# A change to a kernel

A Trainium2 kernel in raw Bass. Each change is traced through the code before it is run; then its result is given, and at the end why.

## The inputs

From the reference program:

~~~python
D_MODEL = 1024
BATCH = 1
SEQ = 1024
DEPTH = 1
CHUNK = 64
NORM_EPS = 1e-6
MIX_WIDTH = D_MODEL
POOL_WIDTH = MIX_WIDTH // 2
POOL_WINDOWS = (2, 4, 8, 16)
POOL_GROUPS = len(POOL_WINDOWS)
POOL_GROUP_DIM = POOL_WIDTH // POOL_GROUPS
GDN_HEAD_DIM = 128
GDN_WIDTH = MIX_WIDTH - POOL_WIDTH
GDN_HEADS = GDN_WIDTH // GDN_HEAD_DIM
CONV_WIDTH = 4
SPLIT_POINTS = (POOL_WIDTH, POOL_WIDTH + GDN_WIDTH, POOL_WIDTH + 2 * GDN_WIDTH, POOL_WIDTH + 3 * GDN_WIDTH, POOL_WIDTH + 4 * GDN_WIDTH, POOL_WIDTH + 4 * GDN_WIDTH + GDN_HEADS)
IN_PROJ_COLS = POOL_WIDTH + 4 * GDN_WIDTH + 2 * GDN_HEADS
PEER_HEADS = 8
PEER_N_KEYS = 128
PEER_N_EXPERTS = PEER_N_KEYS * PEER_N_KEYS
PEER_QUERY_DIM = 256
PEER_HALF = PEER_QUERY_DIM // 2
PEER_TOPK = 16
PEER_TOKEN_BLOCK = 128
kernel_name = "hybrid_pool_gdn_peer_block"
~~~

The reference program's inputs, by name, type and shape:

~~~text
x: float32 [1, 1024, 1024]
norm_mix_gain: float32 [1, 1024]
w_in: float32 [1, 1024, 2568]
conv_w: float32 [1, 4, 1536]
a_log: float32 [1, 4]
dt_bias: float32 [1, 4]
gdn_out_gain: float32 [1, 128]
w_pool: float32 [1, 4, 128, 128]
b_pool: float32 [1, 4, 128]
pool_scale: float32 [1, 512]
w_out: float32 [1, 1024, 1024]
norm_ffn_gain: float32 [1, 1024]
peer_w_query: float32 [1, 1024, 2048]
peer_sub_keys_1: float32 [1, 8, 128, 128]
peer_sub_keys_2: float32 [1, 8, 128, 128]
peer_expert_u: float32 [1, 16384, 1024]
peer_expert_v: float32 [1, 16384, 1024]
norm_final_gain: float32 [1024]
~~~

## The kernel

This version passes the check below. Parts that the changes do not touch are left out, as marked.

~~~python
from contextlib import ExitStack, contextmanager
import numpy as np
import concourse.bass as bass
from concourse import mybir
P = 128
SEQ, DM = 1024, 1024
TILES = SEQ // P
DB = DM // P
CHUNK = 64
HALF = 512
HEADS = 4
HD = 128
# ... lines 13 to 16 left out
PHEADS, NKEYS, TOPK = 8, 128, 16
QD = 2 * P
PICKS = PHEADS * TOPK
LEVELS = (2, 4, 8, 16, 32)
RING = 8
# ... lines 22 to 37 left out
class Chain:
    def __init__(self, engine, sem):
        self.engine, self.sem, self.base, self.n = engine, sem, 0, 0
    def mark(self, instruction):
        self.n += 1
        instruction.then_inc(self.sem, 1)
    def settle(self):
        self.engine.wait_ge(self.sem, self.base + self.n)
    def link(self, instruction):
        self.mark(instruction)
        self.settle()
# ... lines 49 to 70 left out
    cols = [j == i, np.broadcast_to(np.arange(TOPK), (P, TOPK)), (j % CHUNK) == i[:, :CHUNK], np.ones((P, P)), level, same & (j <= i), same & (j > i)]
    for w in POOL_WINDOWS:
        cols.append(np.broadcast_to(1.0 / np.minimum(np.arange(PAD) + 1, w), (P, PAD)))
    return np.concatenate([c.astype(np.float32) for c in cols], axis=1)
# ... lines 75 to 77 left out
def build(nc, a, out):
    F32, I32, U32 = mybir.dt.float32, mybir.dt.int32, mybir.dt.uint32
    ALU, ACT, AX = mybir.AluOpType, mybir.ActivationFunctionType, mybir.AxisListType
    PE, V, A, G = nc.tensor, nc.vector, nc.scalar, nc.gpsimd
    ds = bass.ds
    top = ExitStack()
    def sb(name, cols, dtype=F32):
        return top.enter_context(nc.sbuf_tensor(name, [P, cols], dtype))[:, :]
    def sem(name):
        return top.enter_context(nc.semaphore(name))
# ... lines 88 to 91 left out
    def over_cols(ap, cols=P):
        return ap.unsqueeze(2).to_broadcast([ap.shape[0], ap.shape[1], cols])
    with top:
        bank = [top.enter_context(nc.psum_tensor(f"bank{n}", [P, HALF], F32))[:, :] for n in range(8)]
        vc = Chain(V, sem("vector_chain"))
# ... lines 97 to 101 left out
        eps_col = sb("eps_col", 1)
        late = sb("late", 2 * 8 * DM)
        ring_mem = sb("ring_mem", RING * 2 * DM + EXTRA)
        work = sb("work", WORK)
        w_out = x_all
        w_score = late
        FS, PW = FRONT * P, PASS * P
# ... lines 109 to 126 left out
        causal, after = masks[:, 0:P], masks[:, P:2 * P]
# ... lines 128 to 142 left out
        wc_in = [sem(f"wc_in{n}") for n in range(4)]
        x_in = [sem(f"x_in{n}") for n in range(TILES - 2)]
        x_first_in, x_second_in, eps_set, const_in, wz_in, small_in, gains_in = (
            sem(n) for n in ("x_first_in", "x_second_in", "eps_set", "const_in", "wz_in", "small_in", "gains_in"))
        sq_made, ms_made, root_made, rstd_made = (sem(n) for n in ("sumsq_made", "mean_made", "root_made", "rstd_made"))
        hn_made, turned, tile_kept, z_made, z_kept, hn_kept = (
            sem(n) for n in ("hn_made", "hn_turned", "hn_tile_kept", "z_made", "z_kept", "hn_kept"))
# ... lines 150 to 153 left out
        with nc.Block() as block:
            @block.sync
            def _(sp):
                sp.dma_start(x_all[:, 0:DM], a["x"][0:P, :]).then_inc(x_first_in, 16)
                sp.dma_start(gain_mix, a["gain_mix"].partition_broadcast(P)).then_inc(const_in, 16)
                sp.dma_start(kept, a["constants"][:, 0:N_KEPT]).then_inc(const_in, 16)
                sp.dma_start(x_all[:, ORDER[1] * DM:(ORDER[1] + 1) * DM], a["x"][ORDER[1] * P:(ORDER[1] + 1) * P, :]).then_inc(x_second_in, 16)
                sp.dma_start(wz, a["wz"]).then_inc(wz_in, 16)
                for t in ORDER[2:]:
                    sp.dma_start(x_all[:, t * DM:(t + 1) * DM], a["x"][t * P:(t + 1) * P, :]).then_inc(x_in[ORDER.index(t) - 2], 16)
# ... lines 164 to 167 left out
                sp.dma_start(per_head_in, a["per_head"].partition_broadcast(P)).then_inc(small_in, 16)
# ... lines 169 to 173 left out
            def _(act):
                def root_mean(n):
                    if n > 1:
                        act.wait_ge(x_in[n - 2], 16)
                    A.activation(junk, x_all[:, ORDER[n] * DM:(ORDER[n] + 1) * DM], ACT.Square, accum_out=stat[:, n:n + 1]).then_inc(sq_made, 1)
                    act.wait_ge(ms_made, n + 1)
                    A.activation(stat[:, n + 16:n + 17], stat[:, n + 8:n + 9], ACT.Sqrt).then_inc(root_made, 1)
                def keep(n):
# ... lines 182 to 186 left out
                    A.activation(hn_tile[n % 4][:, HALF:DM], bank[1], ACT.Copy).then_inc(tile_kept, 1)
# ... lines 188 to 213 left out
            def _(dve):
                def mean(n):
                    dve.wait_ge(sq_made, n + 1)
                    V.tensor_scalar(stat[:, n + 8:n + 9], stat[:, n:n + 1], 1.0 / DM, EPS, ALU.mult, ALU.add).then_inc(ms_made, 1)
                def scale(n):
# ... lines 219 to 226 left out
                V.memset(eps_col, EPS).then_inc(eps_set, 1)
# ... lines 228 to 301 left out
        w_out_in = sem("w_out_in")
        pool_w_in, proj_made, raw_kept, sums_made, silu_made, pooled, pool_kept, pads_made = (
            sem(n) for n in ("pool_w_in", "proj_made", "raw_kept", "sums_made", "silu_made", "pooled", "pool_kept", "pads_made"))
# ... lines 305 to 308 left out
        z_silu, z_stored, pool_stored, qkv_stored, hn_stored = (sem(n) for n in ("z_silu", "z_stored", "pool_stored", "qkv_stored", "hn_stored"))
        square_made, square_sum, norm_root, normed = (sem(n) for n in ("square_made", "square_sum", "norm_root", "qk_normed"))
        soft_in, soft_e, soft_l, dec_made, sums_done, exps_done = (
            sem(n) for n in ("softplus_in", "softplus_exp", "softplus_log", "log_decay_made", "decay_sums_made", "decay_exps_made"))
        with nc.Block() as block:
# ... lines 314 to 383 left out
            def _(act):
# ... lines 385 to 391 left out
                def silu(u):
# ... lines 393 to 395 left out
                    if u < 8:
# ... lines 397 to 399 left out
                        A.activation(square[u % 2], at, ACT.Square).then_inc(square_made, 1)
                def norm_sqrt(u):
# ... lines 402 to 404 left out
                    A.activation(root[u % 2], bank[4 + u % 2], ACT.Sqrt, bias=eps_col).then_inc(norm_root, 1)
                act.wait_ge(small_in, 96)
                A.activation(stat[:, 0:HEADS], a_log, ACT.Exp).then_inc(soft_e, 1)
                A.activation(by_tile(beta), b_raw, ACT.Exp, scale=-1.0).then_inc(soft_e, 1)
# ... lines 409 to 432 left out
            def _(dve):
# ... lines 434 to 467 left out
                def pool_out(g):
# ... lines 469 to 471 left out
                    V.tensor_scalar(pool_t[:, g * FS + P:(g + 1) * FS], bank[4 + g % 2][:, P:],
                                    b_pool[:, g:g + 1], pool_scale[:, g:g + 1], ALU.add, ALU.mult).then_inc(pool_kept, 1)
# ... lines 474 to 498 left out
            def _(pool):
                for buf in (raw[0], raw[1], y[0]):
                    G.memset(buf[:, 0:PAD], 0.0)
                G.memset(y[1][:, 0:PAD], 0.0).then_inc(pads_made, 1)
        mixed_out, x_tile_in = sem("mixed_out"), sem("x_tile_in")
        cut = Cut(work[:, lasting.at:])
        h_now, hf_tile = cut(DM), [cut(DM), cut(DM)]
        hf_t = cut(DM)
        diag_mem = cut(DIAGS * CHUNK)
# ... lines 508 to 514 stand in the diff
        same = cut(2 * TOPK * TOPK)
        left, pairs = same[:, 0:2 * P], same[:, 2 * P:4 * P]
        pos, pos_hl = cut(TOPK).bitcast(U32), found.bitcast(U32)
        dots, scored_gelu = cut(TOPK), cut(TOPK)
        state = cut(HEADS * P)
        f_stat, n_stat, last_sum = stat[:, 0:4], stat[:, 4:8], stat[:, 8:9]
        ring = [ring_mem[:, n * 2 * DM:(n + 1) * 2 * DM] for n in range(RING)]
# ... lines 522 to 527 left out
                self.sums, self.means, self.roots, self.rstds = (o_stat[stats][:, 2 * n:2 * n + 2] for n in range(4))
                self.ends = ends[stats]
        spare, beside, over_hn = Cut(z_all), Cut(o_all[:, 4 * FS:]), Cut(ring_mem[:, 4 * 2 * DM:RING * 2 * DM])
        idle_place = work[:, lasting.at + cut.at:lasting.at + cut.at + DM]
# ... lines 532 to 537 stand in the diff
        raw_t = qkv_t.rearrange("p (n h s) -> p n h s", n=3, h=HEADS)
        def place(u):
            return places[1 if u == 1 else 0]
        def nth(u, i, each):
            return 2 * i + u + 1 if u < 2 else each * u + i + 1
# ... lines 543 to 550 left out
            return pair((at.q_dec, at.inv_t, at.keys)[kind])
        names = ("rhs_made", "rows_made", "k_in", "qv_in", "turned_kv", "diff_made", "exps_made", "inv_t_made", "inv_turned",
                 "queries_made", "inv_made", "lower_made", "kv_scaled", "prod_made", "prod_kept", "corr_made", "inv_done",
                 "level_done", "uw_made", "uw_kept", "ws_made", "v_new_made", "gain_made", "state_made", "o_made", "o_kept", "mean_made",
# ... lines 555 to 561 stand in the diff
                 "second", "root_made", "done", "stored")
        U = {n: sem("u_" + n) for n in names}
        got = [sem(f"got{n}") for n in range(RING)]
        first_half, last_gain = sem("first_half_out"), sem("last_gain_kept")
        begin_names = ("mixed_half", "h_half", "hf_half", "turned_half", "kept_half", "scored_half")
        B = {n: sem("b_" + n) for n in begin_names}
        key_product, w_score_kept, state_zero = sem("key_product"), sem("w_score_kept"), sem("state_zero")
        STEPS = 35
        FIRST_SLOT = (13, 45)
        WEIGHTS = 17 - BEGUN
        HALVES = 4 * PHEADS
        PROJECT = (75, 77, 80, 82)
        RESIDUAL, NEXT_SUM, NEXT_MEAN, NEXT_ROOT, QUERY, TURN, TURNED = 84, 85, 86, 87, 88, 89, 91
        FFN_GAIN, FIN_GAIN = 86, 8
# ... lines 576 to 582 stand in the diff
        low, high = slice(0, CHUNK), slice(CHUNK, P)
        def deltas(q, n):
            return [(q - first, 2 * n + b) for b, first in enumerate(FIRST_SLOT) if 0 <= q - first < STEPS]
        def window(w):
            return w + FIRST_WINDOW
        def weights_place(w):
            return h_now if 1 <= window(w) % PHEADS <= 4 else idle_place
        def load_late(w):
            return window(w) % PHEADS == 5 or 12 <= GROWTH[w - 1][1] < Z_UNIT
# ... lines 592 to 617 left out
        with nc.Block() as block:
            @block.gpsimd
            def _(pool):
                pool.wait_ge(w_score_kept, FRONT_HALVES)
                pool.wait_ge(D["mixed_made"], 2)
                pool.wait_ge(pool_stored, 16 * 4)
# ... lines 624 to 638 stand in the diff
                    if t > 0:
                        sp.wait_ge(X["h_used"], t)
                        if t > 1:
                            sp.wait_ge(X["f_sumsq"], t - 1)
                        w = t * PHEADS - 4 - FIRST_WINDOW
                        if 0 <= w < GROWN:
                            sp.wait_ge(U["projected"], w + 1)
                    sp.dma_start(h_now, a["x"][t * P:(t + 1) * P, :]).then_inc(x_tile_in, 16)
                def load_pool(t):
                    if t >= FRONT:
                        sp.wait_ge(U["stored"], 16 * PASS_FIRST[(t - FRONT) // PASS + 1])
                    if t > 1:
                        sp.wait_ge(X["out_stored"], 16 * (t - 1))
                    sp.dma_start(hf_tile[t % 2][:, 0:HALF], pool_tiles[t, :, :]).then_inc(X["mixed_in"], 16)
                def store(t):
                    sp.wait_ge(X["out_made"], t + 1)
                    sp.dma_start(out[t * P:(t + 1) * P, :], hf_tile[t % 2]).then_inc(X["out_stored"], 16)
# ... lines 656 to 671 left out
                def load_z(u):
                    sp.wait_ge(D["ws_made"], nth(u, 1, 2))
# ... lines 674 to 678 left out
                    load_query(n)
                sp.dma_start(keys_late, a["keys_late"]).then_inc(w_late_in, 16)
                load_x(0)
                sp.wait_ge(hn_stored, 16 * ((TILES - FRONT) // PASS))
# ... lines 683 to 688 stand in the diff
                sp.wait_ge(qkv_stored, 16 * 12)
                load_late_heads(slice(0, 3))
                for g in range(4):
                    sp.wait_ge(pool_kept, g + 1)
                    sp.dma_start(pool_tiles[1:FRONT, :, g * P:(g + 1) * P].rearrange("t p k -> p t k"),
                                 pool_t[:, g * FS + P:(g + 1) * FS].rearrange("p (t k) -> p t k", t=FRONT - 1)).then_inc(pool_stored, 16)
                load_late_heads(slice(3, 6))
# ... lines 696 to 701 left out
                for t in range(TILES - 1):
# ... lines 703 to 715 left out
                    if t == 0:
# ... lines 717 to 719 left out
                        sp.wait_ge(D["state_made"], nth(3, 1, 2))
                        sp.dma_start(idle_place, a["wc"][4, :, :]).then_inc(U["weights_in"], 16)
                store(TILES - 2)
                sp.wait_ge(first_half, 1)
                sp.dma_start(out[SEQ - P:, 0:HALF], hf_tile[(TILES - 1) % 2][:, 0:HALF]).then_inc(X["out_stored"], 16)
                sp.wait_ge(X["out_made"], TILES)
                sp.dma_start(out[SEQ - P:, HALF:], hf_tile[(TILES - 1) % 2][:, HALF:]).then_inc(X["out_stored"], 16)
                sp.wait_ge(X["out_stored"], 16 * (TILES + 1))
            @block.scalar
            def _(act):
                def delta(s, u):
# ... lines 731 to 739 left out
                    elif s in range(6, 6 + 3 * NL, 3):
                        act.wait_ge(D["prod_made"], nth(u, s // 3 - 2, NL))
# ... lines 742 to 746 left out
                    elif s == 28:
                        act.wait_ge(D["o_made"], u + 1)
                        A.activation(at.solve, at.half[2], ACT.Copy)
                        for h in range(2):
                            m = A.activation(at.dec[:, h * P:(h + 1) * P], at.half[2][:, h * P:(h + 1) * P], ACT.Square,
                                             accum_out=at.sums[:, h:h + 1])
                        m.then_inc(D["o_kept"], 1)
                    elif s == 31:
                        act.wait_ge(D["mean_made"], u + 1)
                        A.activation(at.roots, at.means, ACT.Sqrt).then_inc(D["root_made"], 1)
                    elif s == 34:
                        n = u // 2
                        act.wait_ge(D["gated_turned"], u + 1)
                        if n > 1:
                            act.wait_ge(X["out_stored"], 16 * (n - 1))
                        A.activation(hf_tile[n % 2][:, HALF + u % 2 * W:HALF + (u % 2 + 1) * W], turn_place(u), ACT.Copy,
                                     scale=out_gain).then_inc(D["mixed_made"], 1)
# ... lines 764 to 779 left out
                def turned(t):
                    act.wait_ge(X["hf_turned"], t + 1)
                    A.activation(hf_t[:, 0:HALF], bank[0], ACT.Copy)
                    A.activation(hf_t[:, HALF:DM], bank[1], ACT.Copy).then_inc(X["hf_kept"], 1)
                def gate(n, j):
                    act.wait_ge(X["picked"], n + 1)
                    part = gates[:, ds(j * TOPK, TOPK)]
                    A.activation(part, part, ACT.Exp, accum_out=gate_sum[:, ds(j, 1)]).then_inc(X["gates_made"], 1)
                def cross(t):
                    act.wait_ge(X["used"], t * PICKS + (USED0 + PICKS))
                    for half in range(2):
                        cols = slice(half * HALF, (half + 1) * HALF)
                        A.activation(hf_tile[t % 2][low, cols], low_sum[half][high], ACT.Copy)
                        A.activation(hf_tile[t % 2][high, cols], high_sum[half][low], ACT.Copy).then_inc(X["crossed"], 1)
                def final_sum(t):
                    act.wait_ge(X["straight"], t + 1)
                    act.wait_ge(X["h_used"], min(t + 2, TILES))
                    A.activation(h_now, hf_tile[t % 2], ACT.Square, accum_out=f_stat[:, 0:1]).then_inc(X["f_sumsq"], 1)
                def final_root(t):
                    act.wait_ge(X["f_mean"], t + 1)
                    A.activation(f_stat[:, 2:3], f_stat[:, 1:2], ACT.Sqrt).then_inc(X["f_root"], 1)
                def next_sum(t):
                    act.wait_ge(X["h_made"], t + 1)
                    A.activation(hf_tile[t % 2], h_now, ACT.Square, accum_out=n_stat[:, 0:1]).then_inc(X["n_sumsq"], 1)
                def next_root(t):
                    act.wait_ge(X["n_mean"], t + 1)
                    A.activation(n_stat[:, 2:3], n_stat[:, 1:2], ACT.Sqrt).then_inc(X["n_root"], 1)
                def load_unit(w):
                    if w < GROWN:
                        tile, j = window(w) // PHEADS, window(w) % PHEADS
                        if j == 1:
                            act.wait_ge(X["h_used"], tile + 1)
                            if tile > 0:
                                act.wait_ge(X["f_sumsq"], tile)
                        if j == 5:
                            act.wait_ge(D["gated_turned"], 2 * tile + 4)
                            act.wait_ge(D["state_made"], nth(2 * tile + 3, 1, 2))
                        u = GROWTH[w][1]
                        act.dma_start(weights_place(w), a["wc"][(u + 4) % UNITS if u < Z_UNIT else u, :, :]).then_inc(U["weights_in"], 16)
                def unit(w, k):
# ... lines 820 to 822 left out
                    if k == 2 and 0 <= m < GROWN and i < Z_UNIT:
                        act.wait_ge(U["summed"], sums(w))
                        if i < 12:
# ... lines 826 to 828 left out
                            if i < 8:
                                act.wait_ge(U["silu_made"], silus(w))
                                A.activation(raw_now[:, PAD:], unit_now[:, 0:PW], ACT.Square).then_inc(U["square_made"], 1)
                    if k == 2 and 0 < w < GROWN and load_late(w):
                        load_unit(w)
                    if k == 5 and 0 <= m < GROWN and i < 8:
                        act.wait_ge(U["second"], seconds(w))
                        A.activation(sum_now[:, PAD:], bank[2][:, PW:], ACT.Sqrt, bias=eps_col).then_inc(U["root_made"], 1)
# ... lines 837 to 879 left out
                def gated_identity(q):
# ... lines 881 to 883 left out
                    if q < (TILES - 1) * PICKS:
                        act.wait_ge(X["used"], USED0 + q + 1 - DIAGS)
                        A.activation(diag[k % DIAGS], pair_ident, ACT.Copy, scale=gates[:, ds(j * TOPK + k, 1)]).then_inc(X["weights_made"], 1)
                    else:
                        act.wait_ge(X["used"], USED0 + max(q + 1 - DIAGS // 2, (TILES - 1) * PICKS - DIAGS + 2 * (q % 4) + 2))
                        A.activation(whole_diag[k % (DIAGS // 2)], ident, ACT.Copy, scale=gates[:, ds(j * TOPK + k, 1)]).then_inc(X["weights_made"], 1)
                def pick(t, j, k):
# ... lines 891 to 894 left out
                    act.wait_ge(X["weights_made"], n)
                    of = diag[k % DIAGS] if t < TILES - 1 else whole_diag[k % (DIAGS // 2)]
                    A.activation(of, of, ACT.Copy, scale=scored_gelu[:, k:k + 1]).then_inc(X["diag_made"], 1)
# ... lines 898 to 914 left out
                A.activation(n_stat[:, 2:3], n_stat[:, 1:2], ACT.Sqrt, scale=1.0 / DM, bias=eps_col).then_inc(X["n_root"], 1)
                for half in range(2):
                    act.wait_ge((B["turned_half"], X["hf_turned"])[half], 1)
                    A.activation(hf_t[:, half * HALF:(half + 1) * HALF], bank[half], ACT.Copy).then_inc((B["kept_half"], X["hf_kept"])[half], 1)
# ... lines 919 to 923 left out
                for t in range(TILES):
                    last = t == TILES - 1
                    for q in range(PICKS):
# ... lines 927 to 942 left out
                        if q == PICKS - 1 and not last:
                            cross(t)
                        if last and q == 104:
                            act.wait_ge(X["fin_gain"], TILES)
                            act.wait_ge(X["scored"], TILES * PHEADS)
                            A.activation(hf_t[:, 0:HALF], bank[0], ACT.Copy)
                            A.activation(hf_t[:, HALF:], bank[1], ACT.Copy).then_inc(last_gain, 1)
                        if t > 0 and q == 3:
# ... lines 951 to 961 stand in the diff
                def delta(s, u):
                    at = place(u)
                    first = u // 2 * HEADS + u % 2 * 2
                    two = slice(first, first + 2)
                    causal_only = over_pair(level)
                    if s == 0:
                        if u > 1:
                            dve.wait_ge(D["o_kept"], u)
                            w = (u // 2 - 1) * PHEADS - FIRST_WINDOW
# ... lines 971 to 974 left out
                    elif s == 1:
                        dve.wait_ge(D["rows_made"], u + 1)
                        vc.link(V.tensor_tensor(pair(at.dec), pair(at.half[0]), over_cols(log_sum[:, two]), ALU.subtract))
# ... lines 978 to 1000 left out
                    elif s in range(8, 8 + 3 * NL, 3):
                        n = s // 3 - 2
                        dve.wait_ge(D["corr_made"], nth(u, n, NL))
# ... lines 1004 to 1008 left out
                    elif s in (23, 27):
# ... lines 1010 to 1012 left out
                        dve.wait_ge(D["ws_made"], nth(u, c, 2))
                        V.tensor_tensor(at.dec[of], at.v_beta[of], at.half[0][of], ALU.subtract).then_inc(D["v_new_made"], 1)
                    elif s in (25, 29):
# ... lines 1016 to 1018 left out
                        dve.wait_ge(D["gain_made"], nth(u, c, 2))
# ... lines 1020 to 1025 left out
                        m.then_inc(D["state_made"], 1)
                    elif s == 30:
                        dve.wait_ge(D["o_kept"], u + 1)
                        V.tensor_scalar(at.means, at.sums, 1.0 / HD, EPS, ALU.mult, ALU.add).then_inc(D["mean_made"], 1)
# ... lines 1030 to 1055 left out
                def pool_out(g, at):
                    dve.wait_ge(pooled, g + 1)
                    V.tensor_scalar(front_tile[:, g * P:(g + 1) * P], at[:, 0:P],
                                    b_pool[:, g:g + 1], pool_scale[:, g:g + 1], ALU.add, ALU.mult)
                    V.tensor_scalar(pool_t[:, g * FS + P:(g + 1) * FS], at[:, P:],
                                    b_pool[:, g:g + 1], pool_scale[:, g:g + 1], ALU.add, ALU.mult).then_inc(pool_kept, 1)
                def residual(t):
                    dve.wait_ge(x_tile_in, t * 16 + 16)
                    dve.wait_ge(mixed_out, t + 1)
                    for half in range(2):
                        h = h_now[:, half * HALF:(half + 1) * HALF]
                        m = V.tensor_tensor(h, mixed_bank(t, half), h, ALU.add)
                    m.then_inc(X["h_made"], 1)
                def next_mean(t):
                    dve.wait_ge(X["n_sumsq"], t + 1)
                    V.tensor_scalar(n_stat[:, 1:2], n_stat[:, 0:1], 1.0 / DM, EPS, ALU.mult, ALU.add).then_inc(X["n_mean"], 1)
# ... lines 1072 to 1078 stand in the diff
                    m.then_inc(X["hf_made"], 1)
                def top16(part, values, indices, src, rest, scores=False):
                    if part == 0:
                        vc.mark(V.max(values[:, 0:8], src))
# ... lines 1083 to 1094 left out
                def search(k, n, jp):
# ... lines 1096 to 1131 left out
                    else:
                        vc.settle()
                        vc.link(V.tensor_reduce(found, three, AX.X, ALU.add))
                        V.scalar_tensor_tensor(picks[:, ds(jp * TOPK, TOPK)], found[:, 0:TOPK], float(NKEYS),
                                               found[:, TOPK:], ALU.mult, ALU.add).then_inc(X["picked"], 1)
                        dve.wait_ge(X["picked"], n + 1)
                def gate(n, j):
# ... lines 1139 to 1141 left out
                    V.tensor_scalar(part, part, gate_scale[:, ds(j, 1)], None, ALU.mult).then_inc(X["gates_scaled"], 1)
# ... lines 1143 to 1150 left out
                def final_mean(t):
                    dve.wait_ge(X["f_sumsq"], t + 1)
                    V.tensor_scalar(f_stat[:, 1:2], f_stat[:, 0:1], 1.0 / DM, EPS, ALU.mult, ALU.add).then_inc(X["f_mean"], 1)
                def final_out(t):
                    dve.wait_ge(X["f_root"], t + 1)
# ... lines 1156 to 1158 left out
                    else:
                        dve.wait_ge(last_gain, 1)
                    for half in range(2):
# ... lines 1162 to 1164 left out
                        if t == TILES - 1 and half == 0:
                            m.then_inc(first_half, 1)
                    m.then_inc(X["out_made"], 1)
                def unit(w, k):
# ... lines 1169 to 1178 left out
                    if 0 <= m < GROWN and 12 <= i < Z_UNIT and k == 6:
# ... lines 1180 to 1182 left out
                        V.tensor_scalar(unit_now[:, 0:PW], bank[2][:, PW:], b_pool[:, g:g + 1], pool_scale[:, g:g + 1], ALU.add, ALU.mult).then_inc(U["done"], 1)
# ... lines 1184 to 1206 left out
                    if step == 0 and first_of_tile:
                        dve.wait_ge(X["h_used"], window(w) // PHEADS + 1)
                        dve.wait_ge(X["f_sumsq"], window(w) // PHEADS)
# ... lines 1210 to 1220 left out
                V.memset(dots, 0.0).then_inc(X["used"], USED0)
# ... lines 1222 to 1237 left out
                for half in range(2):
                    dve.wait_ge((B["mixed_half"], mixed_out)[half], 1)
                    h = h_now[:, half * HALF:(half + 1) * HALF]
                    V.tensor_tensor(h, mixed_bank(0, half), h, ALU.add).then_inc((B["h_half"], X["h_made"])[half], 1)
                dve.wait_ge(X["n_sumsq"], 1)
# ... lines 1243 to 1252 stand in the diff
                        search(k, n, n)
                gate(0, 0)
                for t in range(TILES):
                    last = t == TILES - 1
                    for q in range(PICKS):
                        j, k = q // TOPK, q % TOPK
                        n = t * PHEADS + j
                        dve.wait_ge(got[k % RING], (n * TOPK + k) // RING * 16 + 16)
                        row = ring[k % RING][:, 0:DM]
                        V.tensor_tensor_reduce(out=row, in0=row, in1=hf_tile[t % 2], scale=1.0, scalar=0.0, op0=ALU.mult, op1=ALU.add,
                                               accum_out=dots[:, k:k + 1]).then_inc(X["dot_made"], 1)
                        if n + AHEAD < TILES * PHEADS:
                            search(k, n + AHEAD, (j + AHEAD) % PHEADS)
# ... lines 1266 to 1277 left out
                            if q == NEXT_MEAN:
                                next_mean(t + 1)
                            if q == QUERY:
                                query(t + 1)
# ... lines 1282 to 1287 stand in the diff
                final_out(TILES - 1)
            @block.tensor
            def _(pe):
                def two(to, left, right):
                    for h in range(2):
                        c = slice(h * P, (h + 1) * P)
                        m = PE.matmul(to[:, c], left[:, c], right[:, c], start=True, stop=True)
                    return m
                def delta(s, u):
                    at = place(u)
                    mine = state[:, u % 2 * W:(u % 2 + 1) * W]
                    if s == 0:
# ... lines 1300 to 1302 left out
                        if u > 3 and u % 2 == 0:
                            pe.wait_ge(X["out_made"], u // 2 - 1)
# ... lines 1305 to 1328 left out
                    elif s in range(5, 5 + 3 * NL, 3):
                        n = (s - 5) // 3
                        pe.wait_ge(D["lower_made"], nth(u, n, NL))
                        if n == 0:
                            pe.wait_ge(D["inv_made"], u + 1)
                        else:
                            pe.wait_ge(D["inv_done"], nth(u, n - 1, NL - 1))
                        two(at.half[1], at.dec, at.row).then_inc(D["prod_made"], 1)
                    elif s in range(6, 6 + 3 * NL, 3):
                        n = (s - 6) // 3
                        pe.wait_ge(D["prod_kept"], nth(u, n, NL))
                        if n > 0:
                            pe.wait_ge(D["level_done"], nth(u, n - 1, NL))
# ... lines 1342 to 1344 left out
                    elif s == 20:
                        pe.wait_ge(D["level_done"], nth(u, NL - 1, NL))
# ... lines 1347 to 1349 left out
                    elif s == 21:
                        pe.wait_ge(D["uw_kept"], u + 1)
                        if u > 1:
                            pe.wait_ge(D["state_made"], nth(u - 2, 1, 2))
                        two(at.half[0], at.k_beta, mine).then_inc(D["ws_made"], 1)
                    elif s == 25:
                        pe.wait_ge(D["state_made"], nth(u, 0, 2))
                        two(at.half[0], at.k_beta, at.row).then_inc(D["ws_made"], 1)
                    elif s in (23, 27):
                        c = (s - 23) // 4
                        of = (low, high)[c]
                        pe.wait_ge(D["v_new_made"], nth(u, c, 2))
# ... lines 1362 to 1399 left out
                def gain(which):
                    for d in range(DB):
                        m = PE.matmul(bank[d // 4][:, (d % 4) * P:(d % 4 + 1) * P],
                                      gain_cols[:, which * DB + d:which * DB + d + 1].to_broadcast([P, P]), ident, start=True, stop=True)
                    return m
                def ffn_gain(t):
                    pe.wait_ge(X["h_made"], t + 1)
                    gain(0).then_inc(X["ffn_gain"], 1)
                def fin_gain(t):
                    pe.wait_ge(X["hf_kept"], min(t + 2, TILES))
                    if t > 0:
                        pe.wait_ge(X["out_made"], t)
                    gain(1).then_inc(X["fin_gain"], 1)
# ... lines 1413 to 1450 left out
                def project(t, part):
                    if part == 0 and t > 0:
                        pe.wait_ge(X["mixed_in"], t * 16)
                        pe.wait_ge(D["o_kept"], 2 * t + 2)
                        pe.wait_ge(D["state_made"], nth(2 * t + 1, 1, 2))
# ... lines 1456 to 1487 left out
                def head(n, j, blocks=range(DB)):
# ... lines 1489 to 1498 left out
                    for d in blocks:
                        m = PE.matmul(bank[2][:, 0:QD], hf_t[:, d * P:(d + 1) * P],
                                      w_score[:, ds(j * QD + d * (PHEADS * QD), QD)], start=(d == 0), stop=(d == DB - 1))
                    if blocks[-1] == DB - 1:
                        m.then_inc(X["scored"], 1)
                for s in range(STEPS):
# ... lines 1505 to 1512 left out
                        pool_product(2, bank[2])
                    if s == 24 - BEGUN:
                        pool_product(3, bank[2])
                    if WEIGHTS <= s < WEIGHTS + 4:
# ... lines 1517 to 1526 stand in the diff
                            pe.wait_ge(D["mixed_made"], d // 2 - 1)
                        m = PE.matmul(mixed_bank(0, half), hf_tile[0][:, d * P:(d + 1) * P],
                                      w_out[:, d * DM + half * HALF:d * DM + (half + 1) * HALF], start=False, stop=(d == DB - 1))
                    m.then_inc((B["mixed_half"], mixed_out)[half], 1)
                for half in range(2):
                    pe.wait_ge((B["hf_half"], X["hf_made"])[half], 1)
                    for d in range(half * 4, half * 4 + 4):
                        m = PE.transpose(bank[half][:, (d % 4) * P:(d % 4 + 1) * P], hf_tile[0][:, d * P:(d + 1) * P], ident)
# ... lines 1535 to 1548 left out
                for t in range(TILES):
# ... lines 1550 to 1553 left out
                    for q in range(PICKS):
# ... lines 1555 to 1558 left out
                        if last:
                            if q == 0:
                                pe.wait_ge(X["h_made"], t + 1)
                                for half in range(2):
                                    m = PE.matmul(low_sum[half], ident, h_now[:, half * HALF:(half + 1) * HALF], start=True, stop=False)
                                m.then_inc(X["h_used"], 1)
                            pe.wait_ge(X["diag_made"], t * PICKS + q + 1)
                            for half in range(2):
                                m = PE.matmul(low_sum[half], whole_diag[k % (DIAGS // 2)], ring[k % RING][:, DM + half * HALF:DM + (half + 1) * HALF],
                                              start=False, stop=(q == PICKS - 1))
                            m.then_inc(X["used"], 1)
                        elif q == 1:
                            pe.wait_ge(X["h_made"], t + 1)
                            for half in range(2):
                                cols = slice(half * HALF, (half + 1) * HALF)
                                PE.matmul(low_sum[half][low], pair_ident[low], h_now[low, cols], start=True, stop=False)
                                m = PE.matmul(high_sum[half][high], pair_ident[high], h_now[high, cols], start=True, stop=False)
                            m.then_inc(X["h_used"], 1)
                        if k % 2 == 1 and not last:
                            pe.wait_ge(X["diag_made"], t * PICKS + q + 1)
                            for half in range(2):
                                for odd in range(2):
                                    of = diag[(k - 1 + odd) % DIAGS]
                                    row = ring[(k - 1 + odd) % RING][:, DM + half * HALF:DM + (half + 1) * HALF]
                                    PE.matmul(low_sum[half][high if odd else low], of[low], row[low], start=(q == 1 and odd == 1), stop=(q == PICKS - 1))
                                    m = PE.matmul(high_sum[half][low if odd else high], of[high], row[high], start=(q == 1 and odd == 1), stop=(q == PICKS - 1))
                                    if half == 1:
                                        m.then_inc(X["used"], 1)
# ... lines 1587 to 1622 left out
def layout(x, norm_mix_gain, w_in, conv_w, a_log, dt_bias, gdn_out_gain, w_pool, b_pool, pool_scale, w_out,
           norm_ffn_gain, peer_w_query, peer_sub_keys_1, peer_sub_keys_2, peer_expert_u, peer_expert_v,
           norm_final_gain):
    def rows(w):
        w = np.asarray(w)
        return w.reshape(-1, P, w.shape[1]).transpose(1, 0, 2).reshape(P, -1)
    w_in = np.asarray(w_in)[0]
    n_mixed = HALF + 3 * HALF
    n_wide = n_mixed + HALF
    wc = w_in[:, :n_wide].reshape(DB, P, n_wide // P, P).transpose(2, 1, 0, 3).reshape(n_wide // P, P, DM)
    taps = np.asarray(conv_w)[0].reshape(TAPS, 12, P).transpose(2, 1, 0).reshape(P, 12 * TAPS)
    keys = np.stack([np.asarray(peer_sub_keys_1)[0], np.asarray(peer_sub_keys_2)[0]], axis=1).reshape(2 * PHEADS, NKEYS, P).transpose(0, 2, 1)
    queries, early = np.asarray(peer_w_query)[0].reshape(DM, 2 * PHEADS, P).transpose(1, 2, 0), 2 * FRONT_HEADS
    data = {
        "x": np.asarray(x)[0],
        "constants": constants(),
# ... lines 1639 to 1644 stand in the diff
        "per_head": np.concatenate([np.asarray(a_log)[0], np.asarray(dt_bias)[0]]),
        "w_pool": np.asarray(w_pool)[0].transpose(1, 0, 2).reshape(P, 4 * P),
        "w_out": rows(np.asarray(w_out)[0]),
        "w_query": np.concatenate([queries[:early], keys[:early]], axis=2),
        "w_late": queries[early:].reshape(2 * PHEADS - early, P, DB, P).transpose(1, 2, 0, 3).reshape(P, -1),
        "keys_late": keys[early:].transpose(1, 0, 2).reshape(P, -1),
        "experts": np.concatenate([np.asarray(peer_expert_u)[0], np.asarray(peer_expert_v)[0]], axis=1),
    }
    return {n: np.ascontiguousarray(v) for n, v in data.items()}
~~~

## The check

Each version is built for the chip and then run in the instruction-level simulator with its race detector on. The run must end, and the outputs must be finite and agree with the reference within bounds. A version can fail by a data race, a semaphore race, a deadlock, NaN or inf, wrong values, a read of memory that it has not written, or a refusal by the build. The simulator fills memory that was never written with NaN and refuses most reads of bytes that still belong to an earlier tile. The race detector takes semaphore waits and drains, with what follows from them, as order. Queue order serves between TensorE's matmuls and transposes, except in the row-tile case below; on another engine it does not order a compute instruction's write after an earlier compute instruction's read, whatever the distance. It also counts as data races, when nothing orders them, two engines on one PSUM bank and 32-partition quadrant, reads included; two matmuls from different row tiles of one tiling mode into one bank and quadrant; and two Pool instructions in which different Q7 cores both read or both write the same 16 partitions, the cores being counted from each operand's start partition. A wait on an engine's compute instruction covers its earlier compute instructions. Most reads of SBUF or PSUM bytes last written under another tensor's name are refused, padding included.

## Change 1, to the kernel above

~~~diff
--- before.py
+++ after.py
@@ -508,7 +508,6 @@
         diag = [diag_mem[:, n * CHUNK:(n + 1) * CHUNK] for n in range(DIAGS)]
         whole_diag = [diag_mem[:, n * P:(n + 1) * P] for n in range(DIAGS // 2)]
         picks = cut(PICKS).bitcast(I32)
-        pick_now = cut(TOPK).bitcast(I32)
         gates, gate_sum, gate_scale = cut(PICKS), cut(PHEADS), cut(PHEADS)
         val, ix, ix_f = cut(2 * TOPK), cut(2 * TOPK).bitcast(U32), cut(2 * TOPK)
         found, pos_f = cut(2 * TOPK), val
@@ -532,6 +531,7 @@
         places = [Places(cut, [bank[0], bank[1], bank[3]], 0), Places(spare, bank[4:7], 1)]
         w_query = [spare(DM + NKEYS), beside(DM + NKEYS)] + [over_hn(DM + NKEYS) for _ in range(4)]
         w_query_in = [sem(f"w_query_in{n}") for n in range(2 * FRONT_HEADS)]
+        first_gain, first_gain_in = over_hn(DM), sem("first_gain_in")
         keys_late = hn_now[:, 0:2 * (PHEADS - FRONT_HEADS) * NKEYS]
         w_late_in = sem("w_late_in")
         raw_front = raw
@@ -555,7 +555,7 @@
                  "root_made", "z_in", "gated", "gated_turned", "mixed_made")
         D = {n: sem("d_" + n) for n in names}
         names = ("hf_made", "hf_turned", "hf_kept", "scored", "picked", "gates_made", "gates_scaled", "used", "dot_made", "gelu_made",
-                 "weights_made", "diag_made", "f_sumsq", "f_mean", "f_root", "out_made", "out_stored", "picks_now",
+                 "weights_made", "diag_made", "f_sumsq", "f_mean", "f_root", "out_made", "out_stored",
                  "mixed_in", "h_made", "scores_read", "n_sumsq", "n_mean", "n_root", "crossed", "straight", "ffn_gain", "fin_gain", "h_used")
         X = {n: sem("x_" + n) for n in names}
         names = ("hn_in", "weights_in", "w_pool_in", "projected", "history_read", "raw_kept", "summed", "silu_made", "square_made",
@@ -576,7 +576,6 @@
         SCORES = (TOPK - 4, TOPK - 3)
         FRONT_HALVES = 4 * FRONT_HEADS
         FIRST_POOL = 26 - BEGUN
-        FIRST_GAIN = 31
         USED0 = TOPK
         low_sum, high_sum = bank[4:6], bank[6:8]
         first_scores = bank[2][:, 0:P], bank[5][:, 0:P]
@@ -624,15 +623,10 @@
                 for t in range(TILES):
                     for j in range(PHEADS):
                         pool.wait_ge(X["picked"], t * PHEADS + (j + 1))
-                        for half in range(2):
-                            pool.wait_ge(X["used"], t * PICKS + j * TOPK + (USED0 - TOPK + 8 * half + 8))
-                            G.tensor_copy(pick_now[:, half * 8:half * 8 + 8],
-                                          picks[:, ds(j * TOPK + half * 8, 8)]).then_inc(X["picks_now"], 1)
-                            pool.wait_ge(X["picks_now"], t * (2 * PHEADS) + j * 2 + (half + 1))
-                            for k in range(half * 8, half * 8 + 8):
-                                pool.wait_ge(X["used"], t * PICKS + j * TOPK + (USED0 + k - RING + 1))
-                                G.indirect_dma_start(ring[k % RING], None, a["experts"],
-                                                     bass.IndirectOffsetOnAxis(ap=pick_now[:, k:k + 1], axis=0)).then_inc(got[k % RING], 16)
+                        for k in range(TOPK):
+                            pool.wait_ge(X["used"], t * PICKS + j * TOPK + (USED0 + k - RING + 1))
+                            G.indirect_dma_start(ring[k % RING], None, a["experts"],
+                                                 bass.IndirectOffsetOnAxis(ap=picks[:, j * TOPK + k:j * TOPK + k + 1], axis=0)).then_inc(got[k % RING], 16)
             @block.sync
             def _(sp):
                 def load_x(t):
@@ -683,6 +677,7 @@
                 sp.wait_ge(proj_made, UNITS)
                 for n in range(2, 2 * FRONT_HEADS):
                     load_query(n)
+                sp.dma_start(first_gain, a["gain_ffn"].partition_broadcast(P)).then_inc(first_gain_in, 16)
                 load_late_heads(slice(6, 8))
                 sp.wait_ge(D["turned_kv"], 2)
                 sp.wait_ge(D["queries_made"], 2)
@@ -951,11 +946,9 @@
                             final_sum(t - 1)
                         if t > 0 and q == 7:
                             final_root(t - 1)
+                A.activation(f_stat[:, 2:3], eps_col, ACT.Sqrt)
                 act.wait_ge(X["used"], USED0 + TILES * PICKS)
-                for half in range(2):
-                    cols = slice(half * HALF, (half + 1) * HALF)
-                    m = A.activation(h_now[:, cols], low_sum[half], ACT.Square, accum_out=(f_stat[:, 0:1], last_sum)[half])
-                m.then_inc(X["f_sumsq"], 1)
+                A.activation(h_now[:, 0:HALF], low_sum[0], ACT.Square, accum_out=f_stat[:, 0:1]).then_inc(X["f_sumsq"], 1)
                 final_root(TILES - 1)
             @block.vector
             def _(dve):
@@ -1072,7 +1065,7 @@
                 def query(t):
                     dve.wait_ge(X["n_root"], t + 1)
                     vc.link(V.reciprocal(n_stat[:, 3:4], n_stat[:, 2:3]))
-                    dve.wait_ge(X["ffn_gain"], t + 1)
+                    dve.wait_ge(X["ffn_gain"], t)
                     for half in range(2):
                         cols = slice(half * HALF, (half + 1) * HALF)
                         m = V.scalar_tensor_tensor(hf_tile[t % 2][:, cols], h_now[:, cols], n_stat[:, 3:4], bank[half], ALU.mult, ALU.mult)
@@ -1243,10 +1236,10 @@
                 V.tensor_tensor(n_stat[:, 1:2], n_stat[:, 0:1], last_sum, ALU.add).then_inc(X["n_mean"], 1)
                 dve.wait_ge(X["n_root"], 1)
                 vc.link(V.reciprocal(n_stat[:, 3:4], n_stat[:, 2:3]))
-                dve.wait_ge(X["ffn_gain"], 1)
+                dve.wait_ge(first_gain_in, 16)
                 for half in range(2):
                     cols = slice(half * HALF, (half + 1) * HALF)
-                    V.scalar_tensor_tensor(hf_tile[0][:, cols], h_now[:, cols], n_stat[:, 3:4], bank[half],
+                    V.scalar_tensor_tensor(hf_tile[0][:, cols], h_now[:, cols], n_stat[:, 3:4], first_gain[:, cols],
                                            ALU.mult, ALU.mult).then_inc((B["hf_half"], X["hf_made"])[half], 1)
                 for n in range(AHEAD):
                     for k in range(TOPK):
@@ -1282,6 +1275,10 @@
                         unit(n - FIRST_WINDOW, k)
                         if k == 11 and n + 1 < TILES * PHEADS:
                             gate(n + 1, (j + 1) % PHEADS)
+                dve.wait_ge(X["used"], USED0 + TILES * PICKS)
+                vc.link(V.tensor_copy(h_now[:, HALF:], low_sum[1]))
+                vc.link(V.tensor_tensor_reduce(out=hf_tile[TILES % 2][:, 0:HALF], in0=h_now[:, HALF:], in1=h_now[:, HALF:], scale=1.0, scalar=0.0, op0=ALU.mult, op1=ALU.add,
+                                               accum_out=last_sum))
                 dve.wait_ge(X["f_sumsq"], TILES)
                 vc.link(V.tensor_tensor(f_stat[:, 0:1], f_stat[:, 0:1], last_sum, ALU.add))
                 final_mean(TILES - 1)
@@ -1517,10 +1514,6 @@
                         weight_product(s - WEIGHTS)
                     if FIRST_POOL <= s < FIRST_POOL + 8:
                         first_pool(s - FIRST_POOL)
-                    if s == FIRST_GAIN:
-                        pe.wait_ge(D["o_kept"], 2)
-                        pe.wait_ge(D["state_made"], nth(1, 1, 2))
-                        gain(0).then_inc(X["ffn_gain"], 1)
                 for half in range(2):
                     for d in range(4, DB):
                         if half == 0 and d % 2 == 0:
@@ -1639,6 +1632,7 @@
         "gain_mix": np.asarray(norm_mix_gain)[0],
         "gain_cols": np.concatenate([np.asarray(norm_ffn_gain)[0].reshape(DB, P).T, np.asarray(norm_final_gain).reshape(DB, P).T], axis=1),
         "out_gain": np.asarray(gdn_out_gain)[0][:, None],
+        "gain_ffn": np.asarray(norm_ffn_gain)[0],
         "wc": wc,
         "wz": rows(w_in[:, n_mixed + np.concatenate([np.arange(2 * P), HALF + np.arange(8), 2 * P + np.arange(2 * P)])]),
         "per_channel": np.concatenate([taps, np.asarray(b_pool)[0].T, np.asarray(pool_scale)[0].reshape(4, P).T], axis=1),
~~~

### Trace

1. The hunks, in order.
 - `pick_now` goes; later cuts of `work` move down 16 columns.
 - `first_gain` (1024 columns of `over_hn`, inside `ring_mem`) and `first_gain_in` are added.
 - Semaphore `picks_now` and constant `FIRST_GAIN` go.
 - Pool gathers take offsets straight from `picks`; per head two `used` waits, two copies and their waits go.
 - Sync loads `first_gain` after the `load_query` loop.
 - Scalar end: a dummy Sqrt into `f_stat[:, 2:3]`; only bank 4 is squared.
 - `query(t)` waits `ffn_gain` at `t`, not `t + 1`.
 - Tile 0's norm multiplies by `first_gain` instead of banks 0 and 1.
 - Vector end: wait on `used`, copy bank 5 to `h_now[:, HALF:]`, reduce into `hf_tile[TILES % 2][:, 0:HALF]` with `last_sum`.
 - TensorE loses the `FIRST_GAIN` block.
 - `layout` gains `gain_ffn`.

2. Space and operands. The four `w_query` cuts of `over_hn` take 4 * 1152 = 4608 columns; with 1024 more, 5632 of 8192. `first_gain` is `ring_mem` columns 12800 to 13823, in ring slot 6 (12288 to 14335). `work` only shrinks. The new `scalar_tensor_tensor` has both tensors in SBUF on all partitions from 0, legal for VectorE. `gain_ffn` is a 1024-vector broadcast like `gain_mix`.

3. Who else touches `first_gain`'s bytes? The load comes after `sp.wait_ge(hn_stored, ...)` and `sp.wait_ge(proj_made, UNITS)`, the same guards as the `w_query` loads into this region. The first read waits `dve.wait_ge(first_gain_in, 16)`, the full DMA count. The next writer is the gather into slot 6 at t=0, j=0, k=6. It waits `picked` at 1, which VectorE raises later in its stream than the `first_gain` read, so the read is covered. Whether another view of `ring_mem` covers these columns meanwhile is in lines left out.

4. Could a gather read offsets from `picks` that are already overwritten? Head N's picks go into columns `(N % 8) * 16`, replacing head N-8's. VectorE writes them while processing head n = N - AHEAD. For AHEAD below 8, head N-8 is below n, and VectorE has passed `dve.wait_ge(got[k % RING], ...)` for each of its rows, so those gathers have completed. The read after write is held by `pool.wait_ge(X["picked"], t * PHEADS + (j + 1))`. Columns of other heads are disjoint.

5. Do the dropped `used` waits matter? For k=0 the remaining wait is base + 16 - 8 + 1 = base + 9, above the dropped base + 8. For k=8 it is base + 17, above base + 16. At t=0, j=0, k=0 it is 9, met by the memset's 16. The dropped ones guarded `pick_now` only.

6. Does the `ffn_gain` count still fit? Formerly the `FIRST_GAIN` block gave 1, then `ffn_gain(1)` to `ffn_gain(7)` gave 2 to 8. Now those give 1 to 7. `query(1)` waits 1, `query(4)` waits 4, `query(7)` waits 7: each needs exactly its own tile's gain. Tile 0 uses `first_gain_in`.

7. The removed TensorE waits were `o_kept` at 2 and `state_made` at nth(1,1,2) = 4. What writes banks 0 and 1 next? The transposes wait `hf_half`, raised by VectorE after its delta work, including `state_made`. VectorE had also waited `n_root`, which covers earlier ScalarE reads. `mixed_made` at 2 needs `gated_turned`, which follows `o_kept` through mean and root. The banks are free by then.

8. ScalarE's dummy Sqrt overwrites `f_stat[:, 2:3]`, last read by `final_out(6)`. Is that read ordered? At t=7, q=104 ScalarE waits `fin_gain` at 8; `fin_gain(7)` has `pe.wait_ge(X["out_made"], t)`, that is 7, so `final_out(6)` is complete. The later `final_root(7)` write waits `f_mean` at 8, which VectorE raises after waiting `f_sumsq` at 8; that covers the dummy write. Closed.

9. The final split: ScalarE reads bank 4, VectorE reads bank 5. Both wait `used` at 16 + 1024, so TensorE is done, and the banks differ. The Trainium skill's PSUM page makes the collision unit a bank and quadrant, so none arises. VectorE's write to `h_now[:, HALF:]` follows ScalarE's `final_sum(6)` write to `h_now`, because `final_mean(6)` waits `f_sumsq` at 7. TensorE's seeding read of `h_now` comes before its last `used`. `query(7)`'s own read of `h_now` is before `hf_made`, on which the matrix work and then `used` depend. The copy is linked before the reduce reads it, and the reduce is linked before `last_sum` is added.

10. The reduce's discarded product goes to `hf_tile[TILES % 2][:, 0:HALF]`. TILES is 8, so this is `hf_tile[0]`. Who used it last? Tile 6 (6 % 2 = 0). `final_sum(6)` reads it, covered by `f_sumsq`. `final_out(6)` leaves its result there, and `store(6)` runs `sp.dma_start(out[t * P:(t + 1) * P, hf_tile[t % 2])`-style, exactly: `sp.dma_start(out[t * P:(t + 1) * P, :], hf_tile[t % 2]).then_inc(X["out_stored"], 16)`. That DMA reads all 1024 columns, including the 512 now overwritten.

11. Does VectorE learn that this DMA is finished? Its completion is seen only as `out_stored` reaching 16 * 7 = 112. The waits on that semaphore:
 - `load_pool(t)`: 16 * (t - 1), at most 96 for t=7.
 - ScalarE's delta step 34: 16 * (n - 1), at most 96 for n=7.
 - Sync's final wait: 16 * 9 = 144, after VectorE's last output.
 
 96 covers tiles 0 to 5 and not tile 6. The wait `used` at 1040 comes from TensorE, whose printed waits involve `out_made`, `diag_made`, `h_made`. `out_made` at 7 is what permits the store to start; it does not say the store has finished reading.

12. Could a later Sync DMA give the order? After `store(TILES - 2)` Sync waits `first_half`, which VectorE raises in `final_out(7)`, after the reduce. The Trainium skill's DMA page says the only ordering is the completion semaphore. Before the change nothing wrote `hf_tile[0]` after tile 6, since tile 7 works in `hf_tile[1]`, so no wait at 112 was needed. About a hundred picks lie between in time, but elapsed time is not an order for the detector. Lines 1266 to 1277 of VectorE's loop are left out; no printed line supplies the wait.

13. Weighing: gathers, gain load, counts, the bank split and the dummy Sqrt all close. The tile 6 output store and VectorE's scratch write into `hf_tile[0]` are an unordered read and write of SBUF. In practice the store has probably finished, so the values would be right, but the race detector should report it. The forecast is a data race on `hf_tile[0]` at the end of the kernel.

Verdict before the run: it fails with a data race (chance of passing: 10 in 100).

### Result

The version failed with a data race.

~~~text
RaceCondition: Single-core race (core 0)
WRITE(work) without proper synchronization with prior op READ(work) that updates x_out_stored to 112, but this WRITE only waited on x_out_stored >= 96. The prior op is SDMA packets on HWDGE queue of SP (qSPDynamicHW) engines 0,1,2,3,4,5,6,7,8,9,10,11,12,13,14,15 (#149 on engine 0).
Prior Instruction I-5403 :  SP DMACopy wait:S[x_out_made]>=7 out=[dt.float32@out_set+786432:[[1024, 128], [1, 1024]]] in=[dt.float32@work_set+1466:[[8864, 128], [1, 1024]]] queue=qSPDynamicHW mode=Copy oob_is_err=True cce_op=AluOpType.bypass single_packet=False ant_dge_precooked=True  update:S[x_out_stored]+=16
Current Instruction I-20882 : DVE TENSOR_TENSOR_REDUCE wait:S[vector_chain]>=1537 out=[dt.float32@work_set+1466:[[8864, 128], [1, 512]], dt.float32@stat_set+8:[[32, 128], [1, 1]]] in=[dt.float32@work_set+954:[[8864, 128], [1, 512]], dt.float32@work_set+954:[[8864, 128], [1, 512]], 0, 1] isa_opcode=174 verify=True op_name=TENSOR_TENSOR_REDUCE rd1_en=True subdim=0 shape=CustomDveShape.TTSS imm2=0.0 row=1 perf_max=0 stateful=False 
~~~

## Trying a fix

Step 11 found it. The prior READ is `store(6)`, I-5403, which raises `x_out_stored` to 112; the WRITE is the `tensor_tensor_reduce`, I-20882, whose output starts at column 1466, `hf_tile[0]`. VectorE is known only to be past 96, so it needs a wait for 112.

~~~diff
--- before.py
+++ after.py
@@ -1278,4 +1278,5 @@
                 dve.wait_ge(X["used"], USED0 + TILES * PICKS)
                 vc.link(V.tensor_copy(h_now[:, HALF:], low_sum[1]))
+                dve.wait_ge(X["out_stored"], 16 * (TILES - 1))
                 vc.link(V.tensor_tensor_reduce(out=hf_tile[TILES % 2][:, 0:HALF], in0=h_now[:, HALF:], in1=h_now[:, HALF:], scale=1.0, scalar=0.0, op0=ALU.mult, op1=ALU.add,
                                                accum_out=last_sum))
~~~

Stores 0 to 6 give exactly 7 * 16 = 112, so the wait covers the whole read of `hf_tile[0]`. The two stores of tile 7 wait for `first_half` and `out_made` at 8, raised later by VectorE, so neither can race with the count. `store(6)` needs only `out_made` at 7, so no deadlock is expected. The remaining risk is a second fault in the split tail, for instance in the left-out lines of `final_out`. Chance of passing: 88 in 100.

The patched version passed the check.

The run confirms that a wait for 112 before the reduce closes the race, and the check found no second fault behind it; the patched version was not run on a chip. The patch cures the fault and keeps the split sum. It gives up any overlap of the reduce with the tile 6 store, which has probably finished by then. Writing the product over `h_now[:, HALF:]`, in place as the dot products do with `row`, might avoid the wait, but was not run.

## Why change 1 failed

The rule that decides the case is that the signal which lets a DMA start says nothing of its end. A write to bytes that the DMA reads has to be ordered after that read. Here that takes its full completion count, which the Trainium skill's DMA page gives as the ordering that a kernel author has.

Before the change these lines needed no such wait, because nothing wrote `hf_tile[0]` after the tile 6 store began.

On a chip the hazard is real, as no semaphore holds the write back; roughly a tile of work lies between, so actual corruption is unlikely and was not run.

The trace in hindsight. Steps 10 and 11 decided it, and the message confirms their numbers.

Step 12 puts one point too strongly in calling the completion semaphore the only ordering: within one ring, a later packet's write does come after an earlier packet's read. Its conclusion holds, because Sync issues no DMA between `store(TILES - 2)` and its wait for `first_half`, which VectorE raises after the reduce.

Step 7 rests partly on left-out lines of the delta work. The patched version keeps that removal and passes the check. Step 3 left other views of `ring_mem` open, and step 4 assumed `AHEAD` below 8, whose value is not printed; the patched version keeps both edits and passes. Step 12's doubt about the left-out VectorE lines is settled by the message: no wait above 96 stood ahead of the write.

To carry over. When a change gives an instruction a scratch output in a rotating buffer, find the last DMA that reads that buffer and check that the write is ordered after that DMA's read, as by a wait for its full completion count on the writing engine or on one that it has waited for. The signal that started the DMA does not give this order.
